# A change to a kernel

A Trainium2 kernel in raw Bass. Each change is traced through the code before it is run; then its result is given, and at the end why.

## The inputs

From the reference program:

~~~python
D_MODEL = 1024
BATCH = 1
SEQ = 256
DEPTH = 1
N_MEM = 256
D_MIX = D_MODEL
D_MLSTM = D_MIX // 2
N_MLSTM_HEADS = 4
MLSTM_HEAD_DIM = D_MLSTM // N_MLSTM_HEADS
MLSTM_CHUNK = 128
CONV_WIDTH = 5
D_GMLP = D_MIX - D_MLSTM
N_GMLP_GROUPS = 4
GMLP_GROUP_DIM = D_GMLP // N_GMLP_GROUPS
GMLP_CHUNK = 128
N_GATES = 4 * N_MLSTM_HEADS
PROJ_COLS = 4 * D_MLSTM + N_GATES + 2 * D_GMLP
N_XATTN_HEADS = 4
XATTN_HEAD_DIM = D_MODEL // N_XATTN_HEADS
N_EXPERT_GROUPS = 4
EXPERTS_PER_GROUP = 8
N_EXPERTS = N_EXPERT_GROUPS * EXPERTS_PER_GROUP
TOP_K_IN_GROUP = 2
D_EXPERT = D_MODEL // 2
MOE_BLOCK = 128
RMS_EPS = 1e-6
LN_EPS = 1e-5
NEG_INIT = -1e30
DEPTH_2 = 2
N_BRANCHES = 3
NORM_EPS = 1e-6
D_HYENA = 512
HYENA_EMB_DIM = 33
HYENA_FILTER_ORDER = 64
HYENA_FAST_DECAY_PCT = 0.3
HYENA_SLOW_DECAY_PCT = 1.5
HYENA_DECAY_TARGET = 1e-2
GLA_HEADS = 4
GLA_KEY_DIM = 512
GLA_VALUE_DIM = 512
GLA_HEAD_K = GLA_KEY_DIM // GLA_HEADS
GLA_HEAD_V = GLA_VALUE_DIM // GLA_HEADS
GLA_CHUNK = 64
def setup_inputs(seed=0):
    out = dict(first_inputs(seed))
    for name, value in second_inputs(seed + 1).items():
        if name != "x":
            out[name + "_2"] = value
    return out
def setup_inputs(seed=0):
    import zlib
    import numpy as np
    out = dict(_drawn_inputs(seed))
    spreads = {}
    factors = {'conv_b': 4.993, 'b_rg': 8.0, 'ln_v_b': 5.698}
    for name, (base, spread) in spreads.items():
        noise = np.random.default_rng([zlib.crc32(name.encode()), seed]).standard_normal(out[name].shape)
        drawn = base * np.exp(spread * noise) if base else spread * noise
        out[name] = jnp.asarray(drawn.astype(out[name].dtype))
    for name, factor in factors.items():
        out[name] = (out[name] * factor).astype(out[name].dtype)
    return out
~~~

## The kernel

This version passes the check below. Parts that the changes do not touch are left out, as marked.

~~~python
import concourse.bass as bass
from concourse import mybir
import contextlib
import numpy as np
F32 = mybir.dt.float32
F32R = mybir.dt.float32r
BF16 = mybir.dt.bfloat16
I32 = mybir.dt.int32
ALU = mybir.AluOpType
ACT = mybir.ActivationFunctionType
AX = mybir.AxisListType
T = 256
# ... lines 13 to 16 left out
U_MOE = 33
GROUPS = 16
UNITS_PER_GROUP = 12
U_B2 = U_MOE + GROUPS * UNITS_PER_GROUP
# ... lines 21 to 27 left out
N_UNITS = U_B2 + (2 * L_CHUNKS + 1) // 2
# ... lines 29 to 39 left out
N_PAR = _n
# ... lines 41 to 108 left out
    def __init__(self, nc, name, step=1):
        self.sem, self.step, self.n, self.at, self.known = nc.alloc_semaphore(name), step, 0, {}, False
    def up(self, *event):
        self.n += self.step
        if event:
            assert self.at.setdefault(event, self.n) == self.n, (self.sem.name, event)
        return self.sem, self.step
    def __getitem__(self, event):
        event = event if isinstance(event, tuple) else (event,)
# ... lines 118 to 121 left out
class Port:
    def __init__(self, engine=None):
        self.engine, self.met, self.chunk = engine, {}, 0
    def wait_ge(self, sem, value):
        if self.met.get(sem.name, 0) < value:
            self.met[sem.name] = value
            if self.engine:
                self.engine.wait_ge(sem, value)
    def then_inc(self, sem, step):
        return self
    def matmul(self, *a, **k):
        return self.engine.matmul(*a, **k) if self.engine else self
    def transpose(self, *a):
        return self.engine.transpose(*a) if self.engine else self
    def activation(self, *a, **k):
        return self.engine.activation(*a, **k) if self.engine else self
    def preload_act_table_set(self, name):
        return self.engine.preload_act_table_set(name) if self.engine else self
# ... lines 140 to 143 left out
    def scalar_tensor_tensor(self, *a):
        return self.engine.scalar_tensor_tensor(*a) if self.engine else self
# ... lines 146 to 161 left out
    def dma_start(self, *a):
        return self.engine.dma_start(*a) if self.engine else self
# ... lines 164 to 181 left out
R = 7
# ... lines 183 to 185 left out
B2 = 2 * U_B2
MAGIC = 1.5 * 2.0 ** 23
C1, C2 = 6.28125, float(np.float32(2 * np.pi - 6.28125))
C3 = float(np.float32(2 * np.pi - 6.28125 - np.float64(np.float32(C2))))
PI_LO = float(np.nextafter(np.float32(np.pi), np.float32(0)))
SC = 128 ** -0.5
# ... lines 192 to 204 stand in the diff
    home = {u: u % R for u in range(U_MOE)}
    home.update(FIRST_HOMES)
    follow, u = {}, max(FIRST_HOMES) + 1
    for v in range(U_MOE, U_B2):
        slot = home[v]
        if u < LAST_UNIT.get(slot, N_UNITS):
# ... lines 211 to 215 left out
        home[u] = home[u - R]
# ... lines 217 to 219 left out
        self.nc, self.o, self.end = nc, start, end
# ... lines 221 to 229 left out
class Memory:
# ... lines 231 to 234 left out
        self.X = fix("X", [128, 2, 1024])
# ... lines 236 to 255 left out
        self.P = [nc.alloc_psum_tensor(f"P{i}", [128, 512], F32) for i in range(8)]
# ... lines 257 to 294 left out
        self.ST = z("ST", [128, 2, 2, 256], F32R)
# ... lines 296 to 298 left out
        self.YSH = z("YSH", [128, 1024], F32R)
# ... lines 300 to 303 left out
        self.YSL = at("YSL", [128, 1024], CONS_AT + 4 * CON["le"], F32R)
# ... lines 305 to 401 left out
        self.RAW = {}
# ... lines 403 to 405 left out
        self.home, self.follow = homes()
        self.slot = {i: self.RING[:, i, :] for i in range(R)}
# ... lines 408 to 411 left out
        self.free = {b: [] for b in range(8)}
        self.bank = {}
        self.held = set()
        self.turn, self.misc = 0, 0
    def con(self, name, a=0, b=None, p=128):
        c = CON[name]
        return self.CONS[0:p, c + a:c + (CON_WIDTH.get(name, 128) if b is None else b)]
    def par(self, name, i=0, p=128, p0=0):
        return self.PARS[p0:p0 + p, PAR[name] + i:PAR[name] + i + 1]
    def raw(self, c):
        return self.slot[self.home[c // 2]][:, (c % 2) * 1024:(c % 2) * 1024 + 1024]
    def lo(self, c):
# ... lines 424 to 426 left out
    def next_bank(self, event, hold=False):
# ... lines 428 to 433 left out
        self.bank[event] = b
        return b
    def next_misc(self, event):
        self.misc += 1
        b = self.bank[event] = 4 + self.misc % 4
        return b
    def begin(self):
        self.free = {b: [] for b in range(8)}
        self.held = set()
        self.turn, self.misc = 0, 0
def plain(ap):
    return ap.bitcast(F32)
def spread(ap, *shape):
    return ap.unsqueeze(len(ap.shape)).broadcast_to(list(shape))
class Operand:
    def __init__(self, hi, lo, hi_mark, lo_mark):
        self.hi, self.lo, self.hi_mark, self.lo_mark = hi, lo, hi_mark, lo_mark
class Signals:
    def __init__(self, nc):
        self.every = []
        def signal(name, step=1):
            self.every.append(Signal(nc, name, step))
            return self.every[-1]
        self.stream = signal("stream")
        self.unit = signal("unit")
        self.turned = signal("turned")
        self.turn = signal("turn")
        self.product = signal("product")
        self.gathered = signal("gathered")
        self.combined = signal("combined")
        self.gen_p = signal("gen_p")
        self.hi = signal("hi")
        self.square = signal("square")
        self.root = signal("root")
        self.norm_hi = signal("norm_hi")
        self.act_hi = signal("act_hi")
        self.evac = signal("evac")
        self.func = signal("func")
        self.gen_a = signal("gen_a")
        self.lo = signal("lo")
# ... lines 474 to 477 left out
        self.scale = signal("scale")
        self.norm_lo = signal("norm_lo")
        self.act_lo = signal("act_lo")
        self.drain = signal("drain")
# ... lines 482 to 492 left out
        self.landed = {name: signal(f"landed_{name}", 16) for name in (*range(R), *EXTRA)}
# ... lines 494 to 496 left out
        self.wr_in, self.dft_in, self.decay_in = (signal(n, 16) for n in ("wr_in", "dft_in", "decay_in"))
        self.g_final_in, self.zpos_in, self.hbias_in = (signal(n, 16) for n in ("g_final_in", "zpos_in", "hbias_in"))
# ... lines 499 to 513 stand in the diff
        slot = f"ew{(c - B2) // 2}"
        e.wait_ge(*s.unit[max(u for u in range(U_MOE, U_B2) if m.home[u] == slot)])
    e.activation(m.hi(c), m.raw(c), ACT.Copy).then_inc(*s.hi.up(c))
def hi_halves(e, m, s, first, end):
    for c in range(first, end):
        hi_half(e, m, s, c)
def lo_half(e, m, s, c):
    e.wait_ge(*s.hi[c])
    e.tensor_tensor(m.lo(c), m.raw(c), plain(m.hi(c)), ALU.subtract).then_inc(*s.lo_of(c).up(c))
# ... lines 523 to 531 left out
def mean_square(e, m, s, tag, t, n):
    square(e, m, s, m.X[:, t, n * 512:(n + 1) * 512], m.SM[:, 200 + 2 * t + n:201 + 2 * t + n], (1.0 / D) ** 0.5, tag, t, n)
# ... lines 534 to 546 left out
    e.activation(y, y, ACT.Exp, scale=-0.5).then_inc(*s.root.up(tag, t))
# ... lines 548 to 553 left out
    e.scalar_tensor_tensor(a, y, mean, y, ALU.mult, ALU.mult).then_inc(*s.rstd.up("step", tag, t))
# ... lines 555 to 561 left out
def rstd_diagonal(e, m, s, tag, t, before=None):
# ... lines 563 to 566 left out
    e.tensor_scalar(m.DIAG[:, t, :], m.con("ident"), r, -0.5, ALU.mult, ALU.mult).then_inc(*s.diag.up(tag, t))
def norm_turn(e, m, s, tag, x, t):
    e.wait_ge(*s.diag[tag, t])
    for i in range(2):
        b = 4 + 2 * t + i
        for q in range(4):
            k = 4 * i + q
            for sig, event in m.free[b]:
                e.wait_ge(*sig[event])
            p = e.matmul(m.P[b][:, q * 128:(q + 1) * 128], x[:, t, k * 128:(k + 1) * 128], m.DIAG[:, t, :],
                         start=True, stop=True)
        p.then_inc(*s.turned.up(tag, t, i))
        m.free[b] = [(s.norm_lo, (tag, t, 4 * i + 3))]
def norm_hi(e, m, s, tag, hi, gain, t, i):
# ... lines 581 to 585 left out
def norm_lo(e, m, s, tag, hi, lo, gain, t, i):
# ... lines 587 to 592 left out
def normed(s, tag, hi, lo):
    return Operand(hi, lo, lambda k, t: (s.norm_hi, (tag, t, k)), lambda k, t: (s.norm_lo, (tag, t, k)))
def stream_t(e, m, s, c, a, freed, kt=8, parts=1):
    hi, lo = m.hi(c), m.lo(c)
# ... lines 597 to 615 left out
    m.free[b] = [freed]
def rows_part(e, m, s, c, j, t, b, a, pairs):
    hi, lo = m.hi(c), m.lo(c)
    ta = slice(t * 128, (t + 1) * 128)
    for i in range(2):
        k = 2 * pairs[j] + i
        w = slice(i * 512, (i + 1) * 512)
        first, last = j == 0 and i == 0, j == 3 and i == 1
        e.wait_ge(*s.hi[c])
        sig, event = a.hi_mark(k, t)
# ... lines 626 to 632 left out
        sig, event = a.lo_mark(k, t)
# ... lines 634 to 636 left out
def stream_rows(e, m, s, chunks, j, a, freed, pairs=(0, 1, 2, 3)):
    end = len(chunks) - 1
    if j == 0:
        for t in range(2):
            m.next_bank((chunks[0], t), True)
    c = chunks[j]
    hi, lo = m.hi(c), m.lo(c)
    e.wait_ge(*s.hi[c])
    for i in range(2):
        k = 2 * pairs[j] + i
        w = slice(i * 512, (i + 1) * 512)
        for t in range(2):
            b = m.bank[chunks[0], t]
            ta = slice(t * 128, (t + 1) * 128)
            first, last = j == 0 and i == 0, j == end and i == 1
            sig, event = a.hi_mark(k, t)
            e.wait_ge(*sig[event])
            if first:
                for sig, event in m.free[b]:
                    e.wait_ge(*sig[event])
            e.matmul(m.P[b][:, :], a.hi[:, k, ta], hi[:, w], start=first, stop=False)
            e.wait_ge(*s.lo_of(c)[c])
            e.matmul(m.P[b][:, :], a.hi[:, k, ta], lo[:, w], start=False, stop=False)
            sig, event = a.lo_mark(k, t)
            e.wait_ge(*sig[event])
            p = e.matmul(m.P[b][:, :], a.lo[:, k, ta], hi[:, w], start=False, stop=last)
            if last and t == 0:
                p.then_inc(*s.stream.up("t0", c))
                m.held.discard(b)
                m.free[b] = [freed(0)]
    p.then_inc(*s.stream.up(c))
    if j == end:
        m.held.discard(b)
        m.free[b] = [freed(1)]
def stream_tile(e, m, s, c0, j, t, a, freed, pairs=(0, 1, 2, 3)):
    if j == 0:
        m.next_bank((c0, t))
    b = m.bank[c0, t]
    p = rows_part(e, m, s, c0 + j, j, t, b, a, pairs)
    if t == 1:
        p.then_inc(*s.stream.up(c0 + j))
    elif j == 3:
        p.then_inc(*s.stream.up("t0", c0 + j))
    if j == 3:
        m.free[b] = [freed]
# ... lines 682 to 724 left out
        e.tensor_tensor(v, v, m.LNG[:, :], ALU.mult).then_inc(*s.gained.up("mult", t))
# ... lines 726 to 758 left out
    for sig, event in m.free[7]:
# ... lines 760 to 765 left out
    m.free[7] = [(s.drain, ("columns",))]
# ... lines 767 to 811 left out
    for sig, event in m.free[4]:
# ... lines 813 to 819 left out
    m.free[4] = [(s.drain, ("weights", h))]
    e.wait_ge(*s.vec["nc"])
    for sig, event in m.free[5]:
# ... lines 823 to 827 left out
    m.free[5] = [(s.drain, ("exponents", h))]
# ... lines 829 to 832 left out
    for sig, event in m.free[b]:
# ... lines 834 to 838 left out
    m.free[b] = [(s.evac, ("caug", h))]
    e.wait_ge(*s.drain["weights", h])
    for sig, event in m.free[6]:
# ... lines 842 to 846 left out
    m.free[6] = [(s.drain, ("outs", h))]
    for sig, event in m.free[7]:
# ... lines 849 to 851 left out
    m.free[7] = [(s.drain, ("inters", h))]
# ... lines 853 to 861 left out
    for sig, event in m.free[b]:
# ... lines 863 to 868 left out
    m.free[b] = [(s.act_lo, ("y", 2 * p_ + 1))]
# ... lines 870 to 872 left out
    for sig, event in m.free[b]:
# ... lines 874 to 882 left out
    m.free[b] = [(s.drain, ("gmlp", 2 * half + 1))]
# ... lines 884 to 912 left out
    for t, landed in enumerate((s.mem0_in, s.mem1_in)):
# ... lines 914 to 941 left out
    e.activation(rt, rt, ACT.Exp, scale=-1.0).then_inc(*s.func.up("exp f"))
# ... lines 943 to 958 left out
    e.activation(rt, rt, ACT.Exp, scale=-1.0).then_inc(*s.func.up("row scales"))
# ... lines 960 to 1044 left out
    bank = m.P[m.bank[QK_CHUNK[i]]]
# ... lines 1046 to 1068 left out
    e.activation(y, y, ACT.Exp, scale=-0.5).then_inc(*s.func.up("root", *tag))
# ... lines 1070 to 1382 left out
    for sig, event in m.free[b]:
        e.wait_ge(*sig[event])
    e.matmul(m.P[b][:, 0:36], m.con("ones", p=36), m.BRD[:, :], start=True, stop=True).then_inc(*s.product.up("bias"))
    m.free[b] = [(s.drain, ("bias",))]
# ... lines 1387 to 1398 left out
    step = lambda j: stream_rows(e, m, s, (57, 58, 59, 60), j, att, lambda t: (s.drain, ("attended", t, 0)))
# ... lines 1400 to 1423 left out
    m.free[b] = [(s.evac, ("att exp", h))]
def tensor_att_turn(e, m, s, h):
    e.wait_ge(*s.vec["att", h])
    for sig, event in m.free[6]:
# ... lines 1428 to 1433 left out
    m.free[6] = [(s.drain, ("att turned", h))]
# ... lines 1435 to 1437 left out
    for sig, event in m.free[7]:
# ... lines 1439 to 1444 left out
    m.free[7] = [(s.act_lo, ("att", 2 * h + 1))]
# ... lines 1446 to 1507 left out
    e.tensor_scalar(m.BRD[:, :], m.con("ident", 0, 36, p=36), m.par("br", p=36), None,
                    ALU.mult).then_inc(*s.vec.up("bias diagonal"))
# ... lines 1510 to 1574 left out
        for sig, event in m.free[b]:
# ... lines 1576 to 1582 left out
        m.free[b] = [(s.act_lo, ("route", 2 * i + 1))]
# ... lines 1584 to 1587 left out
        for sig, event in m.free[b]:
# ... lines 1589 to 1593 left out
        m.free[b] = [(s.act_lo, ("route", 5 + 2 * i, t))]
def tensor_route(e, m, s):
# ... lines 1596 to 1599 left out
    for sig, event in m.free[b]:
        e.wait_ge(*sig[event])
    for k in range(8):
        if k < 4:
            hi, lo = m.RXH[:, k, :], m.RXL[:, k, :]
            e.wait_ge(*s.act_lo["route", k])
        else:
            hi, lo = m.RUH[:, k - 4, :], m.RUL[:, k - 4, :]
# ... lines 1608 to 1616 left out
    m.free[b] = [(s.evac, ("logits",))]
    e.wait_ge(*s.evac["logits"])
    for sig, event in m.free[1]:
# ... lines 1620 to 1631 left out
    m.free[1] = [(s.count, ("ready",))]
# ... lines 1633 to 1673 left out
    e.tensor_tensor(m.NLO[:, 1, :], m.XN[:, :], plain(m.NHI[:, 1, :]), ALU.subtract).then_inc(*s.gained.up("moe"))
# ... lines 1675 to 1709 left out
    e.tensor_reduce(index, rest, AX.X, ALU.min).then_inc(*s.vec.up("first", tag))
# ... lines 1711 to 1767 left out
    e.tensor_tensor(g32(1), m.P[1][:, 128:192].rearrange("p (t c) -> p t c", t=2), g32(1), ALU.add).then_inc(*s.vec.up("places"))
def vector_route_weights(e, m, s):
    max1, max2, ohg, tmg, tm = (route_small(m, 4, 8 * i, 8) for i in range(5))
    pt, qd, w1, w2 = (route_row(m, 3, 2 * i + 2)[:, 2 * i:2 * i + 2] for i in range(4))
    one, two, weights = route_32(m, ONE), route_32(m, TWO), route_32(m, 5)
# ... lines 1773 to 1797 left out
def first_unit(g):
    return U_MOE + g * UNITS_PER_GROUP
# ... lines 1800 to 1813 left out
ALL_PARTS = ((0, 0), (0, 1), (1, 0), (1, 1))
# ... lines 1815 to 1838 left out
def sync_tables(e, m, s, A):
    e.wait_ge(*s.unit[60])
# ... lines 1841 to 1850 left out
def tensor_experts(e, m, s):
    for step in (2, 3, 4, 5):
        tensor_prepare(e, m, s, 0, step)
    for g in range(GROUPS):
        if g == GROUPS - 2:
            watch_count(e, m, s)
# ... lines 1857 to 1867 stand in the diff
        for k in range(4):
            p = e.transpose(m.P[b][:, k * 128:(k + 1) * 128], m.GS[:, k * 128:(k + 1) * 128], m.con("ident"))
        p.then_inc(*s.turn.up("hidden", g))
        m.free[b] = [(s.evac, ("hidden", g))]
        for G, step in turn_steps(g):
# ... lines 1873 to 1882 left out
def tensor_prepare(e, m, s, G, step):
    if step in (2, 3, 4, 5):
# ... lines 1885 to 1887 left out
        e.wait_ge(*s.norm_lo["moe", 0])
        e.wait_ge(*s.gained["moe"])
        for sig, event in m.free[b]:
# ... lines 1891 to 1897 left out
        m.free[b] = [(s.drain, ("xt", G, q))]
    if step in (7, 8):
        b = m.next_misc(("swt", G, step - 7))
        e.wait_ge(*s.vec["slot weights", G])
        for sig, event in m.free[b]:
# ... lines 1903 to 1906 left out
        m.free[b] = [(s.drain, ("places", G, step - 7))]
def tensor_products(e, m, s, g, which, kp):
    G, r, u = g // 2, (g // 2) % 2, first_unit(g) + 4 * which + kp
    w = m.slot[m.home[u]]
    e.wait_ge(*s.landed[m.home[u]][u])
    e.wait_ge(*s.drain["xt", G, kp])
    for sig, event in m.free[which]:
# ... lines 1914 to 1920 left out
    p.then_inc(*s.unit.up(u))
    if kp == 3:
        m.free[which] = [(s.drain, ("hidden", g))] if which else [(s.evac, ("silu", g))]
def tensor_down(e, m, s, g, k):
    u = first_unit(g) + 8 + k
    w = m.slot[m.home[u]]
    e.wait_ge(*s.landed[m.home[u]][u])
    e.wait_ge(*s.evac["hidden", g])
    for n in range(2):
        for sig, event in m.free[2 + n]:
            e.wait_ge(*sig[event])
# ... lines 1932 to 1937 stand in the diff
def tensor_combine(e, m, s, g):
# ... lines 1939 to 1946 stand in the diff
    for sig, event in m.free[b]:
        e.wait_ge(*sig[event])
    e.matmul(m.P[b][:, :], place, m.YSH[:, n * 512:(n + 1) * 512], start=True, stop=False)
    e.wait_ge(*s.drain["y", g, n])
# ... lines 1951 to 1956 stand in the diff
        if i == 0:
            e.wait_ge(*s.hw1_in[l])
# ... lines 1959 to 1962 left out
        for sig, event in m.free[b]:
# ... lines 1964 to 1966 left out
        m.free[b] = [(s.drain, ("sine", l, i))]
# ... lines 1968 to 1972 left out
        for sig, event in m.free[b]:
# ... lines 1974 to 1976 left out
        m.free[b] = [(s.drain, ("taps", l, t, n))]
# ... lines 1978 to 1982 left out
        for sig, event in m.free[b]:
# ... lines 1984 to 1988 left out
        m.free[b] = [(s.evac, ("filter", l, kind, h))]
def scalar_experts(e, m, s):
    e.preload_act_table_set("silu_and_others")
    for g in range(GROUPS):
# ... lines 1993 to 1996 left out
        e.wait_ge(*s.unit[first_unit(g) + 3])
        if g:
            e.wait_ge(*s.turn["hidden", g - 1])
        e.activation(m.GS[:, :], m.P[0][:, :], ACT.Silu).then_inc(*s.evac.up("silu", g))
        e.wait_ge(*s.turn["hidden", g])
        if g:
# ... lines 2003 to 2021 stand in the diff
def scalar_prepare(e, m, s, G, step):
    h = step - 7
    e.wait_ge(*s.turn["swt", G, h])
    e.wait_ge(*s.square.now)
    if G:
        e.wait_ge(*s.evac["weights", G - 1, h])
    if G > 1:
        e.wait_ge(*s.drain["y", 2 * G - 4 + h, 1])
    e.activation(m.JNK[:, h, 0:256], m.P[m.bank["swt", G, h]][:, 0:256], ACT.Copy,
                 accum_out=slot_weight(m, 2 * G + h)).then_inc(*s.evac.up("weights", G, h))
def scalar_filter(e, m, s, l, i):
# ... lines 2033 to 2035 left out
    if 22 <= i < 26:
        kind, h = (i - 22) // 2, i % 2
        e.wait_ge(*s.product["filter", l, kind, h])
        e.wait_ge(*s.unit[first_unit(7)])
# ... lines 2040 to 2047 left out
def vector_experts(e, m, s):
# ... lines 2049 to 2053 left out
    for step in (2, 3, 4, 5):
# ... lines 2055 to 2058 left out
    for g in range(GROUPS):
# ... lines 2060 to 2067 left out
        e.wait_ge(*s.unit[first_unit(g) + 7])
        e.tensor_tensor(m.GS[:, :], m.P[1][:, :], m.GS[:, :], ALU.mult).then_inc(*s.drain.up("hidden", g))
        for G, step in gather_steps(g):
            vector_prepare(e, m, s, G, step)
        for t, n in combine_parts(g, False):
            vector_combine_part(e, m, s, g - 1, t, n)
        for G, step in turn_steps(g):
            vector_prepare(e, m, s, G, step)
        for t, n in combine_parts(g, True):
# ... lines 2077 to 2090 stand in the diff
def vector_prepare(e, m, s, G, step):
    pair = slice(4 * G, 4 * G + 4)
    if step == 1:
        e.wait_ge(*s.vec["places"])
        e.wait_ge(*s.gained["moe"])
        if G:
            e.wait_ge(*s.gathered[G - 1, 3])
            e.wait_ge(*s.vec["slot weights", G - 1])
# ... lines 2099 to 2103 left out
    if step in (2, 3, 4, 5):
        q = step - 2
        e.wait_ge(*s.gathered[G, q])
        if G > 1:
            e.wait_ge(*s.unit[first_unit(2 * G - 3) + 7])
        if G % 2:
            e.wait_ge(*s.unit[39])
# ... lines 2111 to 2113 left out
    if step == 6:
        if G:
            e.wait_ge(*s.turn["swt", G - 1, 1])
        e.wait_ge(*s.vec["weight", 1])
        e.wait_ge(*s.vec["slots", G])
        e.tensor_tensor(m.SW[:, :, :].rearrange("p t (e c) -> p t e c", e=4),
                        plain(m.SS[:, :, :]).rearrange("p t (e c) -> p t e c", e=4),
                        spread(route_32(m, 5)[:, :, pair], 128, 2, 4, 64), ALU.mult).then_inc(*s.vec.up("slot weights", G))
    if step in (7, 8):
        h = step - 7
        e.wait_ge(*s.evac["weights", G, h])
        if G > 1:
# ... lines 2126 to 2131 stand in the diff
            vector_combine_part(e, m, s, g, t, n)
# ... lines 2133 to 2138 stand in the diff
        first = 8 if i > 7 else 0
        j = i - first
        hp = lambda n: m.PARS[0:64, PAR[f"hf{l}"] + n:PAR[f"hf{l}"] + n + 1]
        if j == 0:
            e.wait_ge(*s.product["sine", l, first])
            if l:
                e.wait_ge(*s.product["filter", 0, 1, 1])
            e.tensor_scalar(m.FA[:, :], m.P[m.bank["sine", l, first]][0:64, 0:256], hp(2 if first else 0),
                            hp(3 if first else 1), ALU.add, ALU.mult).then_inc(*s.drain.up("sine", l, first))
        if j == 1:
            e.wait_ge(*s.drain["sine", l, first])
            e.tensor_scalar(m.FB[:, :], m.FA[:, :], 1.0 / (2 * np.pi), MAGIC, ALU.mult,
                            ALU.add).then_inc(*s.vec.up("turns", l, first))
        if j == 2:
            e.wait_ge(*s.vec["turns", l, first])
            e.tensor_scalar(m.FB[:, :], m.FB[:, :], -MAGIC, None, ALU.add).then_inc(*s.vec.up("reduce", l, first, 2))
        if 3 <= j < 6:
            e.wait_ge(*s.vec["reduce", l, first, j - 1])
            e.scalar_tensor_tensor(m.FA[:, :], m.FB[:, :], -(C1, C2, C3)[j - 3], m.FA[:, :], ALU.mult,
                                   ALU.add).then_inc(*s.vec.up("reduce", l, first, j))
        if j == 6:
            e.wait_ge(*s.vec["reduce", l, first, 5])
            e.tensor_scalar(m.FA[:, :], m.FA[:, :], PI_LO, -PI_LO, ALU.min, ALU.max).then_inc(*s.vec.up("sine", l, first))
# ... lines 2162 to 2247 left out
def vector_general(e, m, s):
    with e.overflow(CAP):
        e.wait_ge(*s.combined[GROUPS - 2, 1, 1])
        e.wait_ge(*s.evac["filter", 1, 1, 1])
        e.wait_ge(*s.gained["moe"])
        for t in range(2):
            p = e.tensor_tensor(m.XN2[:, t, :], plain(m.NHI[:, t, :]), plain(m.NLO[:, t, :]), ALU.add)
        p.then_inc(*s.gen_v.up("rows"))
        for ex in range(32):
# ... lines 2257 to 2259 left out
            p.then_inc(*s.gen_v.up("hidden", ex))
            e.wait_ge(*s.gen_p["turned", ex])
            for i in range(2):
                p = e.tensor_copy(m.HTF[:, 2 * i:2 * i + 2, :], m.P[4 + i][:, :].rearrange("p (k t) -> p k t", k=2))
            p.then_inc(*s.gen_v.up("turned", ex))
# ... lines 2265 to 2267 left out
            for t in range(2):
                for n in range(2):
                    v = m.X[:, t, n * 512:(n + 1) * 512]
# ... lines 2271 to 2276 stand in the diff
    return chunk_of(l, "qk", 2 * (h - 1) + m_) if h else chunk_of(l, "qk0", m_)
def up_chunk(l, i):
    c = chunk_of(l, "ffn", 4)
    return c + i + max(0, i - 4) + max(0, min(i, 20) - 2)
def down_chunk(l, i):
    return up_chunk(l, i + 2) + (1 if i + 2 < 4 else 2) if i < 18 else chunk_of(l, "ffn", 62 + i - 18)
# ... lines 2283 to 2286 left out
def hi_until(e, m, s, end):
    hi_halves(e, m, s, e.chunk, end)
    e.chunk = max(e.chunk, end)
def lo_until(e, m, s, end):
    lo_halves(e, m, s, e.chunk, end)
    e.chunk = max(e.chunk, end)
# ... lines 2293 to 2297 left out
def sync_layer(e, m, s, A, l):
    first = lambda name, i=0: chunk_of(l, name, i) // 2
# ... lines 2300 to 2313 left out
def sync_end(e, m, s, A):
    for t in range(2):
        for n in range(2):
            w = slice(n * 512, (n + 1) * 512)
            e.wait_ge(*s.resid[1, 1, t, n])
            e.dma_start(A["out"][0, t * 128:(t + 1) * 128, w], m.X[:, t, w]).then_inc(*s.out.up(t, n))
    e.wait_ge(*s.out.now)
def raw_turn(e, m, s, tag, t, marks):
    for i in range(2):
        b = 4 + 2 * t + i
        sig, event = marks[i]
        e.wait_ge(*sig[event])
        for sig, event in m.free[b]:
            e.wait_ge(*sig[event])
        for q in range(4):
            k = 4 * i + q
            p = e.transpose(m.P[b][:, q * 128:(q + 1) * 128], m.X[:, t, k * 128:(k + 1) * 128], m.con("ident"))
        p.then_inc(*s.turned.up("raw " + tag, t, i))
# ... lines 2332 to 2362 stand in the diff
    k = lambda h: stream_t(e, m, s, head_chunk(l, 1, h), a, (s.evac, ("k", l, h)))
    hyena = lambda i: stream_t(e, m, s, chunk("hy", i), a, (s.evac, ("hy", l, i)))
# ... lines 2365 to 2434 left out
    raw = normed(s, "raw " + ffn, *m.RAW[ffn])
# ... lines 2436 to 2597 left out
def tensor_ffn_turn(e, m, s, l, t):
    e.wait_ge(*s.evac["bn", l, t])
    for i in range(4):
# ... lines 2601 to 2606 left out
        if t and i % 2:
            p.then_inc(*s.turn.up("bt", l, i // 2))
            m.held.discard(b)
            m.free[b] = [(s.evac, ("bt", l, i // 2))]
def tensor_down_tile(e, m, s, l, i, t):
    c, ta = down_chunk(l, i), slice(t * 128, (t + 1) * 128)
    for n in range(2):
# ... lines 2614 to 2622 left out
        e.wait_ge(*s.lo_of(c)[c])
        p = e.matmul(m.P[b][:, :], m.FH[:, i % 4, ta], m.lo(c)[:, w], start=False, stop=i == 21)
        if i == 21 and n == 0:
# ... lines 2626 to 2636 stand in the diff
    norm_hi(e, m, s, "raw " + tag, hi, gain, t, 1)
def scalar_norm(e, m, s, tag, gain, t):
    norm_hi(e, m, s, tag, m.HA, gain, t, 0)
    norm_hi(e, m, s, tag, m.HA, gain, t, 1)
def scalar_layer(e, m, s, l):
# ... lines 2642 to 2658 stand in the diff
                mean_square(e, m, s, mix, t, n)
    else:
        for t in range(2):
            for n in range(2):
                e.wait_ge(*s.resid[(*before, t, n)])
                mean_square(e, m, s, mix, t, n)
# ... lines 2665 to 2668 left out
    for t in range(2):
        e.wait_ge(*s.stream[chunk("v", 3) if t else ("t0", chunk("v", 3))])
        e.wait_ge(*s.scale[mix, 1])
        e.activation(m.VV[:, t, :], m.P[m.bank[chunk("v"), t]][:, :], ACT.Copy,
                     scale=m.SM[:, 12 + t:13 + t]).then_inc(*s.evac.up("vv", l, t))
# ... lines 2674 to 2882 left out
def scalar_gate(e, m, s, l, which, h):
# ... lines 2884 to 2886 left out
    for t in range(2):
        e.wait_ge(*s.stream[chunks[3] if t else ("t0", chunks[3])])
        if h:
            e.wait_ge(*s.merged[l, which, 0, t])
        elif before:
            e.wait_ge(*s.merged[l, before, 1, t])
        e.activation(m.GSB[:, t, :], m.P[m.bank[chunks[0], t]][:, :],
                     ACT.Sigmoid).then_inc(*s.evac.up("sigmoid", l, which, h, t))
def scalar_merged(e, m, s, l, h):
    for i in (2 * h, 2 * h + 1):
        e.wait_ge(*s.turn["merged", l, i])
# ... lines 2898 to 2902 left out
def scalar_ffn_root(e, m, s, l, t):
    for n in range(2):
# ... lines 2905 to 2913 stand in the diff
    e.wait_ge(*(s.stream[chunk_of(0, "ffn", 61)] if l else s.unit[U_B2 - 1]))
    e.wait_ge(*(s.act_lo["ffn", 0, 21] if l else s.drain["y", GROUPS - 1, 1]))
# ... lines 2916 to 2921 left out
    e.wait_ge(*s.stream[chunk_of(l, "g", 3)])
    e.memset(m.QPC[:, :, :], 0.0).then_inc(*s.cleared_p.up("QPC", l, 0))
    for g in range(4):
# ... lines 2925 to 2935 left out
        ws = pool_window(m, g)
        e.wait_ge(*s.pooled["sum", l, g, g])
        e.tensor_tensor(ws[:, 0:8], ws[:, 0:8], m.con("edge", 16 * g, 16 * g + 8), ALU.mult).then_inc(*s.pooled.up("edge", l, g))
# ... lines 2939 to 2941 left out
    for h in range(2):
        e.wait_ge(*s.vec["spectrum", l, h])
        e.tensor_tensor(m.YY[:, 0, h, :], m.YY[:, 0, h, :], m.TMP[:, 0, :], ALU.subtract).then_inc(*s.waved.up("y", l, h, 0))
# ... lines 2945 to 2949 left out
    lo_half(e, m, s, chunk_of(l, "ffn", 12))
    for c in tail:
        lo_half(e, m, s, c)
def pool_window(m, g):
    w = 2 << g
# ... lines 2955 to 2967 stand in the diff
    norm_lo(e, m, s, "raw " + tag, hi, lo, gain, t, 1)
def vector_norm(e, m, s, tag, gain, t):
    norm_lo(e, m, s, tag, m.HA, m.LA, gain, t, 0)
    norm_lo(e, m, s, tag, m.HA, m.LA, gain, t, 1)
# ... lines 2972 to 2976 left out
def vector_post_tile(e, m, s, l, w, t, bank):
# ... lines 2978 to 2984 left out
    for n in range(2):
        x = m.X[:, t, n * 512:(n + 1) * 512]
# ... lines 2987 to 2989 left out
    e.wait_ge(*s.gain_in[l, w])
    e.tensor_scalar(m.GB[:, :], m.GB[:, :], -0.5, None, ALU.mult).then_inc(*s.vec.up("gain", l, w))
# ... lines 2992 to 3001 stand in the diff
    for t in range(2):
        rstd_step(e, m, s, mix, t)
# ... lines 3004 to 3007 left out
    for t in range(2):
        if l:
            vector_scale(e, m, s, mix, t)
        else:
            mean, y, a, r = rstd_columns(m, t, 200)
            e.wait_ge(*s.vec["final scale", t])
# ... lines 3014 to 3104 left out
    for i in range(22):
# ... lines 3106 to 3122 left out
        e.tensor_tensor(m.FL[:, i % 4, :], m.GEL[:, r, :], plain(m.FH[:, i % 4, :]),
                        ALU.subtract).then_inc(*s.act_lo.up("ffn", l, i))
# ... lines 3125 to 3134 left out
    if l == 0:
        vector_raw(e, m, s, "mix1", "mix_pre1", 0)
        lo_until(e, m, s, chunk_of(1, "g"))
    vector_post_tile(e, m, s, l, 1, 1, m.P[7])
def vector_final_norm(e, m, s):
# ... lines 3140 to 3145 stand in the diff
        rstd_last(e, m, s, "final", t)
    for t in range(2):
        mean, y, a, r = rstd_columns(m, t, 200)
        e.wait_ge(*s.rstd["final", t])
        e.tensor_scalar(m.SM[:, 14 + t:15 + t], r, -0.5, None, ALU.mult).then_inc(*s.vec.up("final scale", t))
    for n in range(2):
        for t in range(2):
# ... lines 3153 to 3159 stand in the diff
    e.wait_ge(*s.pooled[l, g])
    e.scalar_tensor_tensor(x, pool_window(m, g), 1.0 / (2 << g), x, ALU.mult, ALU.subtract).then_inc(*s.vec.up("pooled", l, g))
def vector_decay(e, m, s, l, t):
# ... lines 3163 to 3277 left out
def gpsimd_program(e, m, s):
    gpsimd_start(e, m, s)
# ... lines 3280 to 3286 stand in the diff
    m, s = Memory(nc), Signals(nc)
    tensor_program(Port(), m, s)
# ... lines 3289 to 3310 left out
def host_arrays(I):
    ws = np.zeros((N_UNITS, 128, 2048), np.float32)
# ... lines 3313 to 3394 left out
    par = np.zeros((128, N_PAR), np.float32)
# ... lines 3396 to 3440 left out
~~~

## The check

Each version is built for the chip and then run in the instruction-level simulator with its race detector on. The run must end, and the outputs must be finite and agree with the reference within bounds. A version can fail by a data race, a semaphore race, a deadlock, NaN or inf, wrong values, a read of memory that it has not written, or a refusal by the build. The simulator fills memory that was never written with NaN and refuses most reads of bytes that still belong to an earlier tile.

## Change 1, to the kernel above

~~~diff
--- before.py
+++ after.py
@@ -192,13 +192,13 @@
 XS = 256 ** -0.5
 CON_WIDTH = {"iota": 64, "onehot": 512, "cf": 130, "cb": 130, "m2": 64, "edge": 64, "lrone": 1}
 LOW_ON_POOL = {1, 3} | {B2 + l * L_CHUNKS + L_AT[n] + i for l, n, i in
-                        ((0, "v", 0), (0, "v", 3), (0, "g", 0), (0, "g", 2),
+                        ((0, "g", 0), (0, "g", 2),
                          (1, "v", 0), (1, "v", 1), (1, "v", 3), (1, "g", 0), (1, "g", 2),
                          (0, "ffn", 12), (1, "ffn", 12))}
 EXTRA = ("ek1", "egs", "ez", "ef2", "ef1", "ext", "eha", "ela", "ew0", "ew1", "ew2", "ewr")
 ONCE = U_MOE + 12
 LAST_UNIT = {"egs": ONCE, "ext": ONCE, "ef1": U_MOE + 28, "ef2": U_MOE + 28, "eha": U_MOE + 28, "ela": U_MOE + 28,
-             "ewr": U_MOE + 28, "ek1": U_MOE + 6 * UNITS_PER_GROUP, "ez": U_B2, "ew0": U_B2, "ew1": U_B2, "ew2": U_B2}
+             "ewr": U_MOE + 28, "ek1": U_MOE + 6 * UNITS_PER_GROUP, "ez": U_B2, "ew0": U_B2 - 4, "ew1": U_B2, "ew2": U_B2}
 FIRST_HOMES = {33: "ek1", 34: "egs", 35: "ez", 36: "ef2", 37: "ef1", 38: 5, 40: 6, 41: "eha", 42: "ela", 43: 0, 39: "ext",
                44: 1, 45: "ew0", 46: 2, 47: 3, 48: 4, 49: "ew1", 50: "ew2", 51: "ewr"}
 def homes():
@@ -499,15 +499,21 @@
         self.hw1_in, self.hw2_in, self.hw3_in = (signal(n, 16) for n in ("hw1_in", "hw2_in", "hw3_in"))
         self.gw2_in, self.pool_w_in, self.tab_in = (signal(n, 16) for n in ("gw2_in", "pool_w_in", "tab_in"))
         self.gain_in, self.gen_in, self.out = (signal(n, 16) for n in ("gain_in", "gen_in", "out"))
+        self.first_in = signal("first_in", 16)
     def lo_of(self, c):
         return self.lo_p if c in LOW_ON_POOL else self.lo
     def counted(self):
         for sig in self.every:
             sig.known, sig.total, sig.n = True, sig.n, 0
 def fetch(e, m, s, A, u):
+    if u == U_B2:
+        w = m.slot[m.home[u]]
+        e.dma_start(w[:, 0:1024], A["ws"][u][:, 0:1024]).then_inc(*s.first_in.up(0))
+        e.dma_start(w[:, 1024:2048], A["ws"][u][:, 1024:2048]).then_inc(*s.landed[m.home[u]].up(u))
+        return
     e.dma_start(m.slot[m.home[u]], A["ws"][u]).then_inc(*s.landed[m.home[u]].up(u))
 def hi_half(e, m, s, c):
-    e.wait_ge(*s.landed[m.home[c // 2]][c // 2])
+    e.wait_ge(*(s.first_in[0] if c == B2 else s.landed[m.home[c // 2]][c // 2]))
     if c >= B2 + NH or NH <= c < B2:
         e.wait_ge(*s.stream[c - NH])
     elif c >= B2:
@@ -1857,11 +1863,13 @@
         for which in range(2):
             for kp in range(4):
                 tensor_products(e, m, s, g, which, kp)
+                if g == GROUPS - 1 and kp % 2:
+                    tensor_part_turn(e, m, s, 2 * which + kp // 2)
         for G, step in gather_steps(g):
             tensor_prepare(e, m, s, G, step)
         for t, n in combine_parts(g, False):
             tensor_combine_part(e, m, s, g - 1, t, n)
-        b = m.next_misc(("hidden", g))
+        b = m.bank["hidden", g] = m.next_misc(("hidden", g)) if g < GROUPS - 1 else 0
         e.wait_ge(*s.drain["hidden", g])
         for sig, event in m.free[b]:
             e.wait_ge(*sig[event])
@@ -1932,6 +1940,8 @@
         for x in range(2):
             p = e.matmul(m.P[2 + n][x * 64:(x + 1) * 64, :], m.HT[:, k, x * 64:(x + 1) * 64],
                          w[:, x * 1024 + n * 512:x * 1024 + n * 512 + 512], start=k == 0, stop=k == 3)
+        if n == 0 and u == U_B2 - 1:
+            p.then_inc(*s.product.up("last rows"))
     p.then_inc(*s.unit.up(u))
     if k == 3:
         m.free[2], m.free[3] = [(s.drain, ("y", g, 0))], [(s.drain, ("y", g, 1))]
@@ -1939,8 +1949,9 @@
     for t in range(2):
         for n in range(2):
             tensor_combine_part(e, m, s, g, t, n)
-def tensor_combine_part(e, m, s, g, t, n):
-    b = m.next_misc(("combined", g, t, n))
+def tensor_combine_part(e, m, s, g, t, n, bank=None):
+    b = m.next_misc(("combined", g, t, n)) if bank is None else bank
+    m.bank["combined", g, t, n] = b
     place = m.ST[:, (g // 2) % 2, g % 2, t * 128:(t + 1) * 128]
     e.wait_ge(*s.drain["places", g // 2, g % 2])
     e.wait_ge(*s.evac["y", g, n])
@@ -1951,6 +1962,29 @@
     e.matmul(m.P[b][:, :], place, m.YSL[:, n * 512:(n + 1) * 512], start=False,
              stop=True).then_inc(*s.combined.up(g, t, n))
     m.free[b] = [(s.drain, ("moe", g, t, n))]
+def tensor_part_turn(e, m, s, i):
+    b = 4 + i
+    for t, n in ALL_PARTS:
+        e.wait_ge(*s.drain["moe", GROUPS - 2, t, n])
+    for sig, event in m.free[b]:
+        e.wait_ge(*sig[event])
+    for k in (2 * i, 2 * i + 1):
+        for t in range(2):
+            c = (k % 2) * 256 + t * 128
+            p = e.matmul(m.P[b][:, c:c + 128], m.X[:, t, k * 128:(k + 1) * 128], m.con("ident"), start=c == 0, stop=False)
+    p.then_inc(*s.turned.up("x part", i))
+def tensor_last_turned(e, m, s, n):
+    g = GROUPS - 1
+    place = m.ST[:, (g // 2) % 2, g % 2, :]
+    e.wait_ge(*s.drain["places", g // 2, g % 2])
+    for rows, there in ((m.YSH, s.evac), (m.YSL, s.drain)):
+        e.wait_ge(*there["y", g, n])
+        for k in range(4 * n, 4 * n + 4):
+            b = 4 + k // 2
+            p = e.matmul(m.P[b][:, (k % 2) * 256:(k % 2) * 256 + 256], rows[:, k * 128:(k + 1) * 128], place, start=False,
+                         stop=rows is m.YSL and k % 2 == 1)
+            m.free[b] = [(s.norm_lo, ("raw mix0", k))]
+    p.then_inc(*s.turned.up("raw mix0", n))
 def tensor_filter(e, m, s, l, i):
     if i in (0, 8):
         b = m.next_misc(("sine", l, i))
@@ -2003,19 +2037,27 @@
             e.wait_ge(*s.unit[first_unit(g) - 1])
         e.activation(m.HT[:, :, :], m.P[m.bank["hidden", g]][:, :].rearrange("p (k s) -> p k s", k=4),
                      ACT.Copy).then_inc(*s.evac.up("hidden", g))
+        if g == GROUPS - 1:
+            e.preload_act_table_set("natural_log_exp_and_others")
         for G, step in turn_steps(g):
             scalar_prepare(e, m, s, G, step)
         for l, i in filter_steps(FILTER_PRODUCTS, g):
             scalar_filter(e, m, s, l, i)
-        e.wait_ge(*s.unit[first_unit(g) + 11])
-        if g:
-            e.wait_ge(*s.combined[g - 1, 1, 1])
-        e.wait_ge(*s.evac["weights", g // 2, g % 2])
+        if g == GROUPS - 1:
+            break
         for n in range(2):
-            e.activation(m.YSH[:, n * 512:(n + 1) * 512], m.P[2 + n][:, :], ACT.Copy,
-                         scale=slot_weight(m, g)).then_inc(*s.evac.up("y", g, n))
+            scalar_rows(e, m, s, g, n)
         if g == GROUPS - 2:
             scalar_general(e, m, s)
+def rows_done(s, g, n):
+    return s.product["last rows"] if g == GROUPS - 1 and n == 0 else s.unit[first_unit(g) + 11]
+def scalar_rows(e, m, s, g, n):
+    e.wait_ge(*rows_done(s, g, n))
+    if g:
+        e.wait_ge(*s.combined[g - 1, 1, 1])
+    e.wait_ge(*s.evac["weights", g // 2, g % 2])
+    e.activation(m.YSH[:, n * 512:(n + 1) * 512], m.P[2 + n][:, :], ACT.Copy,
+                 scale=slot_weight(m, g)).then_inc(*s.evac.up("y", g, n))
 def slot_weight(m, g):
     c = 184 + 2 * ((g // 2) % 2) + g % 2
     return m.SM[:, c:c + 1]
@@ -2077,14 +2119,10 @@
             vector_combine_part(e, m, s, g - 1, t, n)
         for l, i in filter_steps(FILTER_LATE, g):
             vector_filter(e, m, s, l, i)
-        e.wait_ge(*s.unit[first_unit(g) + 11])
-        if g:
-            e.wait_ge(*s.combined[g - 1, 1, 1])
+        if g == GROUPS - 1:
+            break
         for n in range(2):
-            e.wait_ge(*s.evac["y", g, n])
-            e.scalar_tensor_tensor(m.YSL[:, n * 512:(n + 1) * 512], m.P[2 + n][:, :], slot_weight(m, g),
-                                   plain(m.YSH[:, n * 512:(n + 1) * 512]), ALU.mult,
-                                   ALU.subtract).then_inc(*s.drain.up("y", g, n))
+            vector_rows(e, m, s, g, n)
         if g == GROUPS - 2:
             vector_combine(e, m, s, g)
             vector_general(e, m, s)
@@ -2126,6 +2164,13 @@
             e.wait_ge(*s.combined[2 * G - 4 + h, 1, 1])
         e.tensor_scalar(m.ST[:, G % 2, h, :], m.P[m.bank["swt", G, h]][:, 0:256], 0.0, None,
                         ALU.is_gt).then_inc(*s.drain.up("places", G, h))
+def vector_rows(e, m, s, g, n):
+    e.wait_ge(*rows_done(s, g, n))
+    if g:
+        e.wait_ge(*s.combined[g - 1, 1, 1])
+    e.wait_ge(*s.evac["y", g, n])
+    e.scalar_tensor_tensor(m.YSL[:, n * 512:(n + 1) * 512], m.P[2 + n][:, :], slot_weight(m, g),
+                           plain(m.YSH[:, n * 512:(n + 1) * 512]), ALU.mult, ALU.subtract).then_inc(*s.drain.up("y", g, n))
 def vector_combine(e, m, s, g):
     for t in range(2):
         for n in range(2):
@@ -2133,6 +2178,8 @@
 def vector_combine_part(e, m, s, g, t, n):
     v = m.X[:, t, n * 512:(n + 1) * 512]
     e.wait_ge(*s.combined[g, t, n])
+    if g == GROUPS - 1:
+        e.wait_ge(*s.turned["x part", 3])
     e.tensor_tensor(v, m.P[m.bank["combined", g, t, n]][:, :], v, ALU.add).then_inc(*s.drain.up("moe", g, t, n))
 def vector_filter(e, m, s, l, i):
     if 0 <= i < 7 or 8 <= i < 15:
@@ -2271,6 +2318,7 @@
                     p = e.scalar_tensor_tensor(v, m.P[2 * t + n][:, :], route_32(m, 2)[:, t, ex:ex + 1], v, ALU.mult, ALU.add)
             p.then_inc(*s.gen_v.up("out", ex))
         e.wait_ge(*s.gen_v["out", 31])
+LAST_PARTS = ((0, 0), (1, 0), (0, 1), (1, 1))
 def chunk_of(l, name, i=0):
     return B2 + l * L_CHUNKS + L_AT[name] + i
 def head_chunk(l, m_, h):
@@ -2332,31 +2380,37 @@
         m.free[b] = [(s.norm_lo, ("raw " + tag, t, 4 * i + 3))]
 def tensor_between(e, m, s):
     g = GROUPS - 1
-    m.misc = 3
-    for t, n in ((0, 0), (0, 1), (1, 0)):
-        tensor_combine_part(e, m, s, g, t, n)
-    raw_turn(e, m, s, "mix0", 0, [(s.drain, ("moe", g, 0, n)) for n in range(2)])
-    tensor_combine_part(e, m, s, g, 1, 1)
+    step = lambda j: stream_rows(e, m, s, range(chunk_of(0, "v"), chunk_of(0, "v") + 4), j, raw_x(m, s),
+                                 lambda t: (s.evac, ("vv", 0, t)))
+    m.turn = 0
+    tensor_last_turned(e, m, s, 0)
+    tensor_combine_part(e, m, s, g, 0, 0, 2)
+    step(0)
+    tensor_last_turned(e, m, s, 1)
+    tensor_combine_part(e, m, s, g, 1, 0, 4)
+    tensor_combine_part(e, m, s, g, 0, 1, 2)
+    tensor_combine_part(e, m, s, g, 1, 1, 3)
+    for j in range(1, 4):
+        step(j)
+def raw_x(m, s):
+    hi, lo = m.RAW["mix0"]
+    return Operand(hi, lo, lambda k, t: (s.norm_hi, ("raw mix0", k)), lambda k, t: (s.norm_lo, ("raw mix0", k)))
 def tensor_layer(e, m, s, l):
     mix, ffn = f"mix{l}", f"ffn{l}"
     chunk = lambda name, i=0: chunk_of(l, name, i)
-    raw = normed(s, "raw " + mix, *m.RAW[mix])
+    raw = normed(s, "raw " + mix, *m.RAW[mix]) if l else raw_x(m, s)
     a = normed(s, mix, m.HA, m.LA)
-    for t in range(2):
-        for j in range(4):
-            if (t, j) == (0, 3 if l else 1):
-                if l:
+    if l:
+        for t in range(2):
+            for j in range(4):
+                if (t, j) == (0, 3):
                     raw_turn(e, m, s, "mix1", 1, [(s.resid, (0, 1, 1, n)) for n in range(2)])
-                else:
-                    raw_turn(e, m, s, "mix0", 1, [(s.drain, ("moe", GROUPS - 1, 1, n)) for n in range(2)])
-            stream_tile(e, m, s, chunk("v"), j, t, raw, (s.evac, ("vv", l, t)))
+                stream_tile(e, m, s, chunk("v"), j, t, raw, (s.evac, ("vv", l, t)))
     step = lambda j: stream_rows(e, m, s, range(chunk("g"), chunk("g") + 4), j, raw, lambda t: (s.evac, ("go", l, t)))
-    step(0)
-    norm_turn(e, m, s, mix, m.X, 0)
-    step(1)
-    norm_turn(e, m, s, mix, m.X, 1)
-    step(2)
-    step(3)
+    for j in range(4):
+        if j - (l == 0) in (1, 2):
+            norm_turn(e, m, s, mix, m.X, j - 1 - (l == 0))
+        step(j)
     for i in range(4):
         stream_t(e, m, s, chunk("pool", i), a, (s.evac, ("px", l, i)))
     q = lambda h: stream_t(e, m, s, head_chunk(l, 0, h), a, (s.evac, ("q", l, h)))
@@ -2626,11 +2680,21 @@
             p.then_inc(*s.product.up("down", l, t, 0))
     return p
 def scalar_between(e, m, s):
-    e.preload_act_table_set("natural_log_exp_and_others")
+    g = GROUPS - 1
     e.chunk = B2
-    hi_until(e, m, s, B2 + 2)
-    scalar_raw(e, m, s, "mix0", "gfin", 0)
+    scalar_rows(e, m, s, g, 0)
+    hi_until(e, m, s, B2 + 1)
+    scalar_raw_x(e, m, s, 0, 2)
+    scalar_rows(e, m, s, g, 1)
+    scalar_raw_x(e, m, s, 2, 4)
+    hi_until(e, m, s, B2 + 3)
+    scalar_raw_x(e, m, s, 4, 8)
     hi_until(e, m, s, B2 + 4)
+def scalar_raw_x(e, m, s, first, end):
+    for k in range(first, end):
+        e.wait_ge(*s.turned["raw mix0", k // 4])
+        e.activation(m.RAW["mix0"][0][:, k, :], m.P[4 + k // 2][:, (k % 2) * 256:(k % 2) * 256 + 256], ACT.Copy,
+                     scale=m.par("gfin", k)).then_inc(*s.norm_hi.up("raw mix0", k))
 def scalar_raw(e, m, s, tag, gain, t):
     hi = m.RAW[tag][0]
     norm_hi(e, m, s, "raw " + tag, hi, gain, t, 0)
@@ -2642,17 +2706,19 @@
     mix, ffn = f"mix{l}", f"ffn{l}"
     chunk = lambda name, i=0: chunk_of(l, name, i)
     before = (l - 1, 1)
-    hi_until(e, m, s, chunk("g", 2))
-    scalar_raw(e, m, s, mix, "mix_pre1" if l else "gfin", 1)
+    if l:
+        hi_until(e, m, s, chunk("g", 2))
+        scalar_raw(e, m, s, mix, "mix_pre1", 1)
     if l == 0:
-        for t in range(2):
-            for n in range(2):
-                e.wait_ge(*s.drain["moe", GROUPS - 1, t, n])
-                mean_square(e, m, s, "final", t, n)
+        for t, n in LAST_PARTS:
+            e.wait_ge(*s.drain["moe", GROUPS - 1, t, n])
+            mean_square(e, m, s, "final", t, n)
+        hi_until(e, m, s, chunk("g", 1))
         for t in range(2):
             rstd_log(e, m, s, "final", t)
         for t in range(2):
             rstd_exp(e, m, s, "final", t)
+        hi_until(e, m, s, chunk("g", 2))
         for n in range(2):
             for t in range(2):
                 e.wait_ge(*s.vec["final", t, n])
@@ -2905,9 +2971,6 @@
         e.wait_ge(*s.resid[l, 0, t, n])
         mean_square(e, m, s, f"ffn{l}", t, n)
     rstd_root(e, m, s, f"ffn{l}", t)
-def gpsimd_between(e, m, s):
-    lo_half(e, m, s, B2)
-    lo_half(e, m, s, B2 + 3)
 def gpsimd_layer(e, m, s, l):
     low = [c for c in sorted(LOW_ON_POOL) if chunk_of(l, "v") <= c < chunk_of(l, "ffn")]
     tail = [c for c in sorted(LOW_ON_POOL) if c >= chunk_of(1, "v") and c < chunk_of(1, "g")] if l == 0 else []
@@ -2955,13 +3018,24 @@
     return m.PSA[:, max(0, 2 * g - 1) + g % 2, :][:, 8 - w // 2:8 - w // 2 + 256]
 def vector_between(e, m, s):
     g = GROUPS - 1
-    for t, n in ((0, 0), (0, 1), (1, 0)):
+    e.chunk = B2
+    vector_rows(e, m, s, g, 0)
+    lo_until(e, m, s, B2 + 1)
+    vector_raw_x(e, m, s, 0, 2)
+    vector_rows(e, m, s, g, 1)
+    vector_combine_part(e, m, s, g, 0, 0)
+    vector_raw_x(e, m, s, 2, 4)
+    lo_until(e, m, s, B2 + 2)
+    for t, n in LAST_PARTS[1:]:
         vector_combine_part(e, m, s, g, t, n)
-    e.chunk = B2
-    lo_until(e, m, s, B2 + 2)
-    vector_combine_part(e, m, s, g, 1, 1)
-    vector_raw(e, m, s, "mix0", "gfin", 0)
-    lo_until(e, m, s, B2 + 4)
+    lo_until(e, m, s, B2 + 3)
+    vector_raw_x(e, m, s, 4, 8)
+def vector_raw_x(e, m, s, first, end):
+    hi, lo = m.RAW["mix0"]
+    for k in range(first, end):
+        e.wait_ge(*s.norm_hi["raw mix0", k])
+        e.scalar_tensor_tensor(lo[:, k, :], m.P[4 + k // 2][:, (k % 2) * 256:(k % 2) * 256 + 256], m.par("gfin", k),
+                               plain(hi[:, k, :]), ALU.mult, ALU.subtract).then_inc(*s.norm_lo.up("raw mix0", k))
 def vector_raw(e, m, s, tag, gain, t):
     hi, lo = m.RAW[tag]
     norm_lo(e, m, s, "raw " + tag, hi, lo, gain, t, 0)
@@ -2992,10 +3066,12 @@
 def vector_layer(e, m, s, l):
     mix, ffn = f"mix{l}", f"ffn{l}"
     chunk = lambda name, i=0: chunk_of(l, name, i)
-    lo_until(e, m, s, chunk("g", 2))
-    vector_raw(e, m, s, mix, "mix_pre1" if l else "gfin", 1)
-    if l == 0:
+    if l:
+        lo_until(e, m, s, chunk("g", 2))
+        vector_raw(e, m, s, mix, "mix_pre1", 1)
+    else:
         vector_final_norm(e, m, s)
+        lo_until(e, m, s, chunk("g", 2))
     for t in range(2):
         e.wait_ge(*s.square[mix, t, 1])
         rstd_mean(e, m, s, mix, t)
@@ -3140,6 +3216,7 @@
     for t in range(2):
         e.wait_ge(*s.square["final", t, 1])
         rstd_mean(e, m, s, "final", t)
+    lo_until(e, m, s, chunk_of(0, "g", 0))
     for t in range(2):
         rstd_step(e, m, s, "final", t)
     for t in range(2):
@@ -3153,7 +3230,6 @@
             x = m.X[:, t, n * 512:(n + 1) * 512]
             e.wait_ge(*s.g_final_in[0])
             e.wait_ge(*s.vec["final scale", t])
-            e.wait_ge(*s.turned["raw mix0", t, 1])
             e.scalar_tensor_tensor(x, x, m.SM[:, 14 + t:15 + t], m.GF2[:, n * 512:(n + 1) * 512], ALU.mult, ALU.mult).then_inc(*s.vec.up("final", t, n))
 def vector_pool(e, m, s, l, g):
     x = m.PXP[:, g, 8:264]
@@ -3280,7 +3356,6 @@
     gpsimd_mixer(e, m, s)
     gpsimd_route(e, m, s)
     gpsimd_experts(e, m, s)
-    gpsimd_between(e, m, s)
     gpsimd_layer(e, m, s, 0)
     gpsimd_layer(e, m, s, 1)
 def program(nc, A):
~~~

### Trace

1. Diff, in order.
 - `LOW_ON_POOL` loses chunks B2 and B2+3. `LAST_UNIT["ew0"]` becomes `U_B2 - 4`.
 - `first_in` is new. `fetch` splits unit U_B2 into two 1024-column DMAs, and `hi_half(B2)` waits `first_in`.
 - Last group g=15: `tensor_part_turn` fills banks 4 to 7, and the hidden transpose uses bank 0.
 - `product "last rows"` is added in `tensor_down`. `tensor_combine_part` gains a bank argument. `tensor_last_turned` adds the expert rows.
 - `scalar_rows` and `vector_rows` are split out, with group 15 moved into the between functions. The table preload moves earlier.
 - `vector_combine_part` waits `turned "x part" 3`.
 - Tensor, scalar and vector between functions are rewritten, and the Pool one is removed.
 - Layer 0 reorders the norm turns and the hi and lo halves. The final norm drops its `raw mix0` wait.

2. Split fetch. Columns 0:1024 carry chunk B2 (`c % 2 == 0`) and post `first_in`; columns 1024:2048 carry B2+1 and post `landed[...]` with event U_B2. `hi_half(B2)` waits the first and `hi_half(B2+1)` the second. Each DMA in flight has its own semaphore, and each wait is for a full 16. A DMA's 16 completions may come from different engines, and the Trainium skill (DMA page) warns about sharing one semaphore between DMAs; no sharing is introduced here. `lo_half` reads the same columns after `s.hi[c]`, so it is ordered behind the landing.

3. `ew0`. Do the hi halves overwrite expert weights? `hi_half` computes `max(u ... if m.home[u] == slot)` from the new homes and waits that unit, so the bound follows the change. Part of the body of `homes` and the addresses of `hi` and `lo` are left out. Vector's low half also comes after `rows_done`, which is unit U_B2-1 except its n=1 half.

4. Part turn. For i=0, k=0,1 and t=0,1 give c = 0, 128, 256, 384. `start=c==0` clears the bank's bits once; the other three find clear bits and overwrite. Later matmuls have start=False, so they add on set bits. For i=3, k=6,7 uses bank 7 with the same columns. One group per bank, no second start before the reads. The last matmul of each pair adds 256 columns at 0 or 256, so it stays within 512. Operands: `rows[:, k*128...]` is [128,128] F32R and `place` is `m.ST[:, 1, 1, :]`, [128,256] F32R, since (15//2)%2=1 and 15%2=1. Result: X transposed plus (place.T @ Y) transposed, which is what the old `raw_turn` read from the updated X.

5. Is X stable while it is read? `tensor_part_turn` waits all four `drain["moe", 14, ...]`. Vector issues those at g=14 through `vector_combine`, before its group 15 work, so no cycle arises. Group 15's updates wait `turned["x part", 3]`, the last of the four reads in tensor order. The overflow path also writes X; the tensor side of that path is left out. Its vector side ends on `gen_v["out", 31]`. Tensor reuses banks 0 to 3 in group 15, but no printed line shows its end wait.

6. Would a later misc allocation hit banks 4 to 7? Hidden 15 takes bank 0; `m.free[0]` is `evac silu 15`, and Silu is the only reader of that product. The bodies of `gather_steps` and `combine_parts` are left out. G runs only to 7, and group 14's parts are combined within g=14 on the vector side, so nothing is evidently left for g=15.

7. "last rows". U_B2-1 = first_unit(15)+11, k=3. After n=0, x=0,1, bank 2 is complete, and the increment rides on the last matmul; MATMULs complete in program order. Scalar reads P[2] while tensor writes P[3], a different bank. The n=1 rows wait `unit[first_unit(15)+11]`. `p` is reassigned in n=1, so no instruction gets both increments.

8. Deadlock walk.
 - Tensor: turned(0) needs evac and drain y 0; both engines do these first.
 - combine(0,0) uses bank 2, whose free is `drain y 15 0`.
 - step(0) needs hi and lo of B2 and raw k=0,1. Scalar order is rows 0, hi B2, raw 0,1; vector order is rows 0, lo B2, raw 0,1.
 - turned(1) needs y 1. Scalar does rows 1 next, and vector follows.
 - combine(1,0) uses bank 4, whose free is `norm_lo raw mix0 1`, already issued.
 - combine(0,1) uses bank 2 and needs `drain moe 0,0`; vector does it after rows 1, when `combined 0,0` is already issued.
 - combine(1,1) uses bank 3, free on `drain y 15 1`.
 - step 1 needs lo B2+1, before vector's remaining combines. step 2 needs lo B2+2 and k=4,5. step 3 needs lo B2+3 and k=6,7.

9. lo B2+3 now sits in `vector_final_norm` after `rstd_mean`, which waits `square final t 1`. Scalar issues hi B2+3 at the end of between, then squares on `drain moe`, and only then hi of g0. None of these squares needs step 3, so no cycle closes. `rstd_log` follows hi g0, whose possible `stream[c - NH]` wait depends on NH, left out; steps before 3 are already supplied.

10. Stream banks. `m.turn = 0` precedes two held banks. If `next_bank` gives 0 and 1, their free entries are `evac hidden 15` and `drain hidden 15`. Banks 2 and 3 stay for combining. The body is left out, so a start at another number cannot be excluded.

11. Pool removal. B2 and B2+3 leave `LOW_ON_POOL`, so `lo_of` gives `s.lo`, and vector's loops cover chunks up to g2. `gpsimd_layer`'s `low` now holds g0 and g2 for layer 0 before its ffn part. The loop over it is left out; selection by position rather than by chunk would drop one.

12. Layer 0 turns. `j - 1 in (1, 2)` gives t=0 before step 2 and t=1 before step 3. Banks 4 to 7 carry free entries `drain moe 1,0`, then `norm_lo` 3, 5, 7. For layer 1, j=1,2 gives t=0,1 as before. Dropping `turned["raw mix0", t, 1]` is covered: X's transposed reads ended at x part 3, which preceded the combines on the same vector queue with a wait.

13. Reads of bank 4 by scalar (k=1) and vector (k=0) can overlap, which the Trainium skill's PSUM page calls a collision on silicon. The kept `norm_hi` and `norm_lo` pair walks shared banks the same way, with k 4i to 4i+3 in one bank, and that version passes the check; no new kind of access arises.

14. Weighing. No printed line yields a certain fault. The riskiest new access is vector's in-place update of X beside tensor's early transposes, closed by `e.wait_ge(*s.turned["x part", 3])`. Remaining doubt lies in `next_bank`, the low half's address and the Pool loop, all unseen. The forecast is that the version should pass.

Verdict before the run: it passes the check (chance of passing: 73 in 100).

### Result

The version failed with a data race.

~~~text
PsumBankConflict: PSUM bank conflict (core 0): DVE READ(P4) and the earlier Activation READ(P4) both use PSUM bank 4, partitions 0-31, and nothing orders them: the earlier instruction is Activation instruction #378 and engine DVE is only synchronized with Activation instructions through #377.
Prior Instruction I-2036 : ACT Activation out=[dt.float32r@rh_mix0_184_set+256:[[2048, 128], [1, 256]]] in=[dt.float32@P4_set+256:[[512, 128], [1, 256]], 0, dt.float32@PARS_55_set+409:[[416, 128], [1, 1]], 0] func=ActivationFunctionType.Copy  update:S[norm_hi]++1
Current Instruction I-5333 : DVE TensorScalarPtr wait:S[norm_hi]>=51 out=[dt.float32r@rl_mix0_185_set:[[2048, 128], [1, 256]]] in=[dt.float32@P4_set:[[512, 128], [1, 256]], dt.float32@PARS_55_set+408:[[416, 128], [1, 1]], dt.float32@rh_mix0_184_set:[[2048, 128], [1, 256]]] op0=AluOpType.mult reverse0=False op1=AluOpType.subtract reverse1=False apply_transpose=False is_tensor_scalar_addr=False is_scalar_tensor_tensor=True is_tensor_tensor_scan=False negate_second_output=False  update:S[norm_lo]++1
~~~

## Trying a fix

Step 13 found this overlap and dismissed it. I-5333 is k=0 of `vector_raw_x`, released at `norm_hi` 51; I-2036, Activation #378, is k=1 in bank P4. Vector must wait for the bank's odd k; waiting there leaves both loops and the tensor order unchanged.

~~~diff
--- before.py
+++ after.py
@@ -3034,5 +3034,5 @@
     hi, lo = m.RAW["mix0"]
     for k in range(first, end):
-        e.wait_ge(*s.norm_hi["raw mix0", k])
+        e.wait_ge(*s.norm_hi["raw mix0", k | 1])
         e.scalar_tensor_tensor(lo[:, k, :], m.P[4 + k // 2][:, (k % 2) * 256:(k % 2) * 256 + 256], m.par("gfin", k),
                                plain(hi[:, k, :]), ALU.mult, ALU.subtract).then_inc(*s.norm_lo.up("raw mix0", k))
~~~

Scalar reads k=0,1 of bank 4 before vector starts there, and likewise for banks 5, 6 and 7. Each scalar call covers whole pairs and needs no vector result between its two members, so the later wait closes no cycle. Bank 4 is still freed by `norm_lo` for k=1. The risk is a second fault behind this one, in `next_bank` or the ring slots, whose lines are left out. A pass is more likely than not. Chance of passing: 83 in 100.

The patched version passed the check.

The run confirms the order that `k | 1` supplies, on the simulator; the patched version was not run on a chip. The patch cures the fault. It gives up the overlap of Vector's even piece with Activation's odd piece in one bank, the overlap that was unsafe. "Vector must wait" is too strong: Activation's odd k could instead wait for `norm_lo` of the even k in `scalar_raw_x`.

## Why change 1 failed

The Trainium skill's PSUM page gives the deciding rule: two different engines must not access one PSUM bank and 32-partition quadrant at once, two reads and disjoint columns included. Before the change these reads went through `norm_hi` and `norm_lo`, whose bodies are left out; that version passes the check, but the printed lines do not show what ordered them.

A chip would be harmed whenever the reads overlap: that page reports `PSUM_COLLISION`, status 1004 and mostly wrong data for a ScalarE read against a VectorE read. This kernel on a chip: not run.

The trace in hindsight. Step 13 went wrong where it closed the matter with "The kept `norm_hi` and `norm_lo` pair walks shared banks the same way". That likeness was assumed: nothing printed shows which event `norm_lo` waits for. The new pair is fully printed. `4 + k // 2` puts both k of a pair in one bank, and the wait on `norm_hi["raw mix0", k]` covers the matching k and the earlier ones, so at the even k it leaves out the odd k of the pair. Those two lines show the unordered pair without any run.

Step 14's "No printed line yields a certain fault" is false for the same reason. That step left this pair out of its ranking and called the X update the riskiest access, which `turned["x part", 3]` closes, as the trace says.

Step 3 also has the exception in `rows_done` the wrong way round: for group 15 the n=0 half waits `product["last rows"]` and the n=1 half waits unit U_B2-1, as step 7 says. So Vector's low half of B2, which comes after `vector_rows` for n=0 alone, is not placed behind unit U_B2-1 by that wait. This slip did not cause the reported fault: the patched version passed with those lines unchanged.

To carry over. When two different engines access one PSUM bank and 32-partition quadrant in several pieces, check that every access of the one is ordered against every access of the other, in either direction, reads against reads included. A wait for the matching piece orders that piece and the earlier ones, but not the pieces that the other engine accesses next. An unordered pair found in printed lines is not closed by likeness to another function.
